# A change to a kernel

A Trainium2 kernel in raw Bass. Each change is traced through the code before it is run; then its result is given, and at the end why.

## The inputs

From the reference program:

~~~python
D_MODEL = 1024
BATCH = 1
SEQ = 256
DEPTH = 1
D_MIX = D_MODEL
ATTN_HEADS = 8
HEAD_DIM = 64
D_ATTN = ATTN_HEADS * HEAD_DIM
CONV_GROUPS = 8
D_CONV = D_MIX - D_ATTN
CONV_WIDTH = 3
IDX_HEADS = 8
IDX_DIM = 64
MAX_TOPK = 256
Q_BLOCK = 128
PEER_HEADS = 8
PEER_KEYS = 128
PEER_EXPERTS = PEER_KEYS * PEER_KEYS
PEER_HALF = 128
PEER_QDIM = 2 * PEER_HALF
PEER_TOPK = 16
EPS = 1e-6
SPLITS = [D_ATTN, D_ATTN, D_ATTN, D_CONV, D_CONV, D_CONV, IDX_HEADS * IDX_DIM, IDX_DIM, IDX_HEADS]
D_IN = sum(SPLITS)
DEPTH_2 = 2
N_Q_HEADS = 8
N_KV_HEADS = 2
ATTN_WIDTH = N_Q_HEADS * HEAD_DIM
KV_WIDTH = N_KV_HEADS * HEAD_DIM
WINDOW = 128
ATTN_BLOCK = 128
GMLP_GROUPS = 4
GMLP_GROUP_DIM = 128
GMLP_WIDTH = GMLP_GROUPS * GMLP_GROUP_DIM
CHUNK = 128
SPLITS_2 = (ATTN_WIDTH, KV_WIDTH, KV_WIDTH, ATTN_WIDTH,
          GMLP_WIDTH, GMLP_WIDTH, GMLP_WIDTH, D_MODEL, D_MODEL)
IN_WIDTH = sum(SPLITS_2)
ALPHA = (2 * DEPTH_2) ** 0.25
BETA = (8 * DEPTH_2) ** -0.25
LN_EPS = 1e-5
def setup_inputs(seed=0):
    out = dict(first_inputs(seed))
    for name, value in second_inputs(seed + 1).items():
        if name != "x":
            out[name + "_2"] = value
    return out
def setup_inputs(seed=0):
    import zlib
    import numpy as np
    out = dict(_drawn_inputs(seed))
    spreads = {}
    factors = {'norm2_w': 3.552,
     'q_norm_w': 8.0,
     'k_norm_w': 8.0,
     'conv_b': 8.0,
     'attn_out_norm_w': 4.049,
     'conv_out_norm_w': 4.512,
     'b_in_2': 8.0,
     'attn_sinks_2': 58.396,
     'gmlp_ln_g_2': 64.0,
     'gmlp_ln_b_2': 64.0,
     'b_spatial_2': 29.177,
     'b_out_2': 3.041}
    for name, (base, spread) in spreads.items():
        noise = np.random.default_rng([zlib.crc32(name.encode()), seed]).standard_normal(out[name].shape)
        drawn = base * np.exp(spread * noise) if base else spread * noise
        out[name] = __import__('jax').numpy.asarray(drawn.astype(out[name].dtype))
    for name, factor in factors.items():
        out[name] = (out[name] * factor).astype(out[name].dtype)
    return out
~~~

## The kernel

This version passes the check below. Parts that the changes do not touch are left out, as marked.

~~~python
from collections import namedtuple
from contextlib import ExitStack
import concourse.bass as bass
from concourse import mybir
ALU = mybir.AluOpType
ACT = mybir.ActivationFunctionType
AX = mybir.AxisListType.X
F32 = mybir.dt.float32
F32R = mybir.dt.float32r
I32 = mybir.dt.int32
U32 = mybir.dt.uint32
P = 128
T = 256
NT = T // P
D = 1024
KC = D // P
HEADS, DH = 8, 64
HC = HEADS * DH // P
TOPK = 64
IDX_SCALE = (64 ** -0.5) * (8 ** -0.5)
ATT_SCALE = DH ** -0.5
EXPERT_HEADS, KEYS, PICKS = 8, 128, 16
LAYERS = 2
ALPHA = (2 * LAYERS) ** 0.25
RMS_EPS, LN_EPS = 1e-6, 1e-5
LOW = -3.0e38
MASKED = -1.0e30
RING = 4
PRING = 4
WUNIT = KC * 256
WPIECE = KC * P
ADA_RING = 5
ADA_TILES = 6 * D // P
ROWS = 8
N1W, N2W, B_ADA, CONV_W, CONV_B, ATT_W, CNV_W, Q_W, K_W, COLS = 0, 8, 16, 64, 76, 80, 84, 88, 89, 90
BQ, BK, BUG, BZG, BZA, BGA, BGG, BOUT, LNG, LNB, LCOLS = 0, 4, 5, 9, 13, 17, 25, 33, 41, 49, 57
RV, RVG, RSP, LROWS = 0, 128, 640, 1152
def halves(name, n=512, chunks=KC, width=256):
    return [(name, at, min(width, n - at), chunks) for at in range(0, n, width)]
# ... lines 40 to 43 left out
MIX_UNITS = len(UNITS_1)
# ... lines 45 to 50 left out
def pieces(units):
    out, place = [], 0
    for n, (name, at, width, chunks) in enumerate(units):
        for j in range(width // P):
            out.append(Piece(n, j * P, chunks, place))
            place += 1
        place += name == "idx"
    return out, -(-place // PRING) * PRING
ADA_AFTER = {3: range(16, 21), 6: (21, 22), 7: (23, 24), 8: (25, 26), 9: (27, 28), 18: range(29, 45), 22: range(45, 48)}
PIECES_1, SPAN_1 = pieces(UNITS_1[:MIX_UNITS])
PIECES_2, SPAN_2 = pieces(UNITS_2)
LO_1 = "p" * 21 + "d" * 16
HI_2 = "p" * 4 + "a" * 10 + "p" * 8 + "a" * 40
LO_2 = "d" * 38 + "p" * 20 + "d" * 4
assert len(LO_1) == len(PIECES_1) and len(LO_2) == len(PIECES_2)
def starts(units):
    at = [0]
    for _, _, width, chunks in units:
        at.append(at[-1] + width * chunks)
    return at
AT_1, AT_2 = starts(UNITS_1), starts(UNITS_2)
EARLY_HEADS = (4, 6, 8)
ROUTE_STEPS = 24
LAYER_STEPS = 32
assert N2 % RING == 0
def head1(h):
    return 2 * (h % 4) + h // 4
class Chain:
    def __init__(self, eng, sem, spare=None):
        self.eng, self.sem, self.base, self.n, self.spare = eng, sem, 0, 0, spare
    def mark(self, ins):
        self.n += 1
        ins.then_inc(self.sem, 1)
    def wait(self, back=0):
        self.eng.wait_ge(self.sem, self.base + self.n - back)
        if self.spare is not None:
            self.eng.sem_inc(self.spare)
    def link(self, ins):
        self.mark(ins)
        self.wait()
    def enter(self, i, per):
        self.start = self.base + self.n
        self.base, self.n, self.per = i * per + self.start, 0, per
    def leave(self, trips):
        assert self.n == self.per, (self.n, self.per)
        self.base, self.n, self.spare = self.start + trips * self.per, 0, None
def build(nc, a, out):
    ctx = ExitStack()
    with ctx:
        def sb(name, shape, dt=F32):
            return ctx.enter_context(nc.sbuf_tensor(name, shape, dt))
        def sem(name):
            return ctx.enter_context(nc.semaphore(name))
        wring = sb("wring", [P, RING, WUNIT])
        whi = sb("whi", [P, PRING, WPIECE], F32R)
        wlo = sb("wlo", [P, PRING, WPIECE], F32R)
        xh = sb("xh", [P, KC, T], F32R)
        xl = sb("xl", [P, KC, T], F32R)
        rows = sb("rows", [P, 2 * ROWS, D])
        xT = sb("xT", [P, KC, T])
# ... lines 111 to 119 left out
        eps = sb("eps", [P, 2])
# ... lines 121 to 127 left out
        ssum = sb("ssum", [P, NT, HEADS])
        ssink = sb("ssink", [P, NT, HEADS])
# ... lines 130 to 133 left out
        mv = sb("mv", [P, NT, 2])
        flat = rows[:, :, :].rearrange("p r d -> p (r d)")
        class Area:
            def __init__(self, ap, at=0):
                self.ap, self.at = ap, at
            def take(self, n):
                self.at += n
                assert self.at <= self.ap.shape[1]
                return self.ap[:, self.at - n:self.at]
# ... lines 143 to 201 left out
        ug = r4.take(HC * T).rearrange("p (c t) -> p c t", t=T)
        zg = r4.take(HC * T).rearrange("p (c t) -> p c t", t=T)
        ytok2 = r4.take(NT * 512).rearrange("p (n f) -> p n f", n=NT)
        sgg = p2[:, 0:KC * T].rearrange("p (c t) -> p c t", t=T)
        brow = r4.take(LAYERS * LROWS)[0:1].rearrange("o (l n) -> o l n", l=LAYERS)
        ya2T = qT
# ... lines 208 to 215 left out
        def full(ap):
            return ap.bitcast(F32)
        pj = ctx.enter_context(nc.psum_tensor("pj", [P, 2, 512], F32))
        aux = ctx.enter_context(nc.psum_tensor("aux", [P, 6, 512], F32))
# ... lines 220 to 233 left out
        proj = sem("proj")
# ... lines 235 to 237 left out
        xh_ready, x_split = sem("xh_ready"), sem("x_split")
        y_hi, y_split, merged_hi, merged_split = sem("y_hi"), sem("y_split"), sem("merged_hi"), sem("merged_split")
# ... lines 240 to 245 left out
        def at(l, per, k):
            return k if l is None else l * per + k
# ... lines 248 to 250 left out
        att2 = {s: sem(f"att2_{s}") for s in names}
# ... lines 252 to 260 left out
        peer_out, peer_turned, x_ready = sem("peer_out"), sem("peer_turned"), sem("x_ready")
        bias_iota, bias_lin, bias_ready = sem("bias_iota"), sem("bias_lin"), sem("bias_ready")
        vn_ready, vn_std, vn_stat = sem("vn_ready"), sem("vn_std"), sem("vn_stat")
# ... lines 264 to 274 left out
        def seats(banks):
            out, m = [], 0
            for b, n in enumerate(banks):
                out += [(b, j, m, m + n) for j in range(n)]
                m += n
            return out
        SEATS_1, SEATS_2 = seats(BANKS_1), seats(BANKS_2)
        assert len(SEATS_1) == M1 and len(SEATS_2) == M2
        def chunk_out(m, l=None, width=T):
            b, j, _, _ = (SEATS_1 if l is None else SEATS_2)[m]
            return pj[:, b % 2, j * T:j * T + width]
        def chunk_wait(eng, m, l=None):
            if l is None:
                eng.wait_ge(proj, SEATS_1[m][3])
            else:
                eng.wait_ge(proj, l * M2 + (M1 + SEATS_2[m][3]))
        def done(units, token_major):
            n, out = 0, []
            for name, at, width, _ in units:
                for j in range(width // P):
                    if name not in token_major:
                        n += 1
                        out.append(n)
                    else:
                        n += NT if at and j == 0 else 0
                        out.append(n if at else n + 1)
                n += name == "idx"
            return out
# ... lines 303 to 306 left out
        A2, D2 = OWN_2.count("a"), OWN_2.count("d")
        def bank_free(pe, m, l=None):
            own, at_ = (OWN_1, SEATS_1) if l is None else (OWN_2, SEATS_2)
            b, j, first, _ = at_[m]
            if j == 0 and b >= 2:
                last = at_[first - 1][2]
                who = own[last - 1]
                n = own[:last].count(who)
                taken_ = {"a": taken_act, "d": taken_dve}[who]
                if l is None:
                    pe.wait_ge(taken_, n)
                else:
                    pe.wait_ge(taken_, l * {"a": A2, "d": D2}[who] + {"a": A1, "d": D1}[who] + n)
        def w_wait(eng, n, l=None):
            if l is None:
                eng.wait_ge(w_loaded[n % RING], 16 * (n // RING + 1))
            else:
                eng.wait_ge(w_loaded[(N1 + n) % RING], l * (16 * N2 // RING) + 16 * ((N1 + n) // RING + 1))
        def w_slot(n, l=None):
            _, _, width, chunks = (UNITS_1 if l is None else UNITS_2)[n]
            s = n % RING if l is None else (N1 + n) % RING
            return wring[:, s, 0:chunks * width].rearrange("p (k n) -> p k n", n=width)
        def parts(n, l=None):
            piece = (PIECES_1 if l is None else PIECES_2)[n]
            return [z[:, piece.place % PRING, 0:piece.chunks * P].rearrange("p (k n) -> p k n", n=P) for z in (whi, wlo)]
        def part_pairs(n):
            def at_(k, l):
                s = (PIECES_1 if l is None else PIECES_2)[n].place % PRING
                return [z[:, s:s + 2, k * P:(k + 1) * P] for z in (whi, wlo)]
            return at_
        def piece_of_unit(n, l=None):
            piece = (PIECES_1 if l is None else PIECES_2)[n]
            return w_slot(piece.unit, l)[:, :, piece.column:piece.column + P]
        def split_hi(eng, n, l=None):
            plan, span = (PIECES_1, 0) if l is None else (PIECES_2, SPAN_2)
            if plan[n].column == 0:
                w_wait(eng, plan[n].unit, l)
            before = [k for k, z in enumerate(plan) if z.place <= plan[n].place - PRING]
            if before:
                if l is None:
                    eng.wait_ge(proj, DONE_1[before[-1]])
                else:
                    eng.wait_ge(proj, l * M2 + (M1 + DONE_2[before[-1]]))
            elif l is not None:
                last = [k for k, z in enumerate(plan) if z.place <= plan[n].place - PRING + span][-1]
                eng.wait_ge(proj, l * M2 + (M1 + DONE_2[last] - M2))
            if l is None or HI_2[n] == "a":
                nc.scalar.copy(parts(n, l)[0], piece_of_unit(n, l)).then_inc(w_hi["a"], 1)
            else:
                eng.sem_inc(pool_spare)
                eng.tensor_copy(parts(n, l)[0], piece_of_unit(n, l)).then_inc(w_hi["p"], 1)
        def split_lo(eng, who, n, l=None):
            assert (LO_1 if l is None else LO_2)[n] == who
            if l is None:
                eng.wait_ge(w_hi["a"], n + 1)
            else:
                by = HI_2[n]
                eng.wait_ge(w_hi[by], l * HI_2.count(by) + ((len(LO_1) if by == "a" else 0) + HI_2[:n + 1].count(by)))
            hi, lo = parts(n, l)
            eng.tensor_tensor(lo, piece_of_unit(n, l), full(hi), ALU.subtract).then_inc(w_lo[who], 1)
        def split_wait(eng, n, l=None):
            if l is None:
                eng.wait_ge(w_lo[LO_1[n]], LO_1[:n + 1].count(LO_1[n]))
            else:
                who = LO_2[n]
                eng.wait_ge(w_lo[who], l * LO_2.count(who) + (LO_1.count(who) + LO_2[:n + 1].count(who)))
        def last_piece(u, plan):
            return max(n for n, z in enumerate(plan) if z.unit == u)
        def q1(h, t):
            return qn[64 * (h // 4):64 * (h // 4) + 64, h % 4, t * P:(t + 1) * P]
        def k1(h, s):
            return kn[64 * (h // 4):64 * (h // 4) + 64, h % 4, 0:s]
        def q2(h, t):
            return qT[64 * (h // 4):64 * (h // 4) + 64, h % 4, t * P:(t + 1) * P]
        def k2(h, s):
            return kT[64 * (h // 4):64 * (h // 4) + 64, 0:s]
        def probs(buf, t, h):
            s = (t + 1) * P
            return buf[t][:, h * s:(h + 1) * s]
        def probs_T(buf, t, s):
            return buf[t][:, s * HEADS * P:(s + 1) * HEADS * P].rearrange("p (h q) -> p h q", q=P)
        def logit_bank(t, h):
            return aux[:, h // 4, (h % 4) * P:(h % 4 + 1) * P] if t == 0 else \
                aux[:, 2 + h // 2, (h % 2) * T:(h % 2 + 1) * T]
        block = ctx.enter_context(nc.Block())
        @block.sync
        def _(sp):
            sp.dma_start(xT[:, :, :], a["xT"].rearrange("c p t -> p c t")).then_inc(x_loaded, 16)
            def load_ada(n):
                if n >= ADA_RING:
                    sp.wait_ge(ada_used, n - ADA_RING + 1)
                sp.dma_start(ada[:, n % ADA_RING, :], a["w_ada"][n]).then_inc(ada_loaded[n % ADA_RING], 16)
            for n in range(2 * KC):
                load_ada(n)
            for n, (name, at, width, chunks) in enumerate(UNITS_1):
                if n >= RING:
                    was = n - RING
                    if was < MIX_UNITS:
                        split_wait(sp, last_piece(was, PIECES_1))
                        if UNITS_1[was][0] == "idx":
                            sp.wait_ge(proj, DONE_1[last_piece(was, PIECES_1)] + 1)
                    elif UNITS_1[was][0] == "wq":
                        sp.wait_ge(queries, UNITS_1[was][1] // P + 2)
                    else:
                        sp.wait_ge(expert_scores, UNITS_1[was][1] // (2 * KEYS) + 2)
                sp.dma_start(wring[:, n % RING, 0:width * chunks], a["w1"][:, AT_1[n]:AT_1[n + 1]]).then_inc(w_loaded[n % RING], 16)
                for k in ADA_AFTER.get(n, ()):
                    load_ada(k)
            sp.wait_ge(queries, 2 * EXPERT_HEADS)
            sp.wait_ge(expert_scores, EXPERT_HEADS)
            with sp.Fori(0, LAYERS) as l:
                for n, (name, at, width, chunks) in enumerate(UNITS_2):
                    slot = (N1 + n) % RING
                    if n >= RING:
                        split_wait(sp, last_piece(n - RING, PIECES_2), l)
                    else:
                        k = last_piece(n - RING + N2, PIECES_2)
                        who = LO_2[k]
                        sp.wait_ge(w_lo[who], l * LO_2.count(who) + (LO_1.count(who) - LO_2[k + 1:].count(who)))
                    sp.dma_start(wring[:, slot, 0:width * chunks],
                                 a["w2"][bass.ds(l, 1), :, AT_2[n]:AT_2[n + 1]].rearrange("o p n -> (o p) n")).then_inc(w_loaded[slot], 16)
            sp.wait_ge(x_ready, KC * (1 + LAYERS))
            sp.dma_start(out.rearrange("c p t -> p c t"), xT[:, :, :]).then_inc(stored, 16)
            sp.wait_ge(stored, 16)
        @block.gpsimd
        def _(pool):
            chain = Chain(pool, pool_chain)
            spare = pool_spare
            pool.memset(eps[:, 0:1], RMS_EPS).then_inc(const_ready, 1)
            pool.memset(eps[:, 1:2], LN_EPS).then_inc(const_ready, 1)
            pool.memset(ones[:, :], 1.0).then_inc(const_ready, 1)
            pool.memset(zeros[:, 0:1], 0.0).then_inc(u_used, ROWS)
# ... lines 439 to 482 left out
                                          base=P, pattern=[[0, HEADS], [-1, T]], channel_multiplier=1))
            pool.affine_select(out=bias8[:, :, :], in_=bias8[:, :, :], compare_op=ALU.is_ge, fill=MASKED,
                               base=-1, pattern=[[0, HEADS], [1, T]], channel_multiplier=-1).then_inc(bias_ready, 1)
            with pool.Fori(0, LAYERS) as l:
                for n in range(PRING):
                    split_hi(pool, n, l)
                pool.wait_ge(x_ready, l * KC + KC)
                pool.wait_ge(taken_dve, l * D2 + D1)
                pool.sem_inc(spare)
                for c in range(KC):
                    ins = pool.tensor_scalar(xb[:, c, :], xT[:, c, :], ALPHA, None, ALU.mult)
                    ins.then_inc(xb_ready, 1)
                for n in range(14, 22):
                    split_hi(pool, n, l)
                for n in range(38, 58):
                    split_lo(pool, "p", n, l)
        @block.scalar
        def _(act):
            chain = Chain(act, act_chain)
            act.dma_start(cbc, a["c"].partition_broadcast(P).rearrange("p o d -> p (o d)")).then_inc(c_loaded, 16)
            act.dma_start(cols[:, :], a["cols"]).then_inc(cols_loaded, 16)
            act.wait_ge(c_loaded, 16)
            nc.scalar.activation(cbc, cbc, ACT.Silu).then_inc(c_silu, 1)
            act.wait_ge(x_loaded, 16)
            for c in range(KC):
                nc.scalar.activation(sq[:, c, :], xT[:, c, :], ACT.Square).then_inc(squares, 1)
            act.wait_ge(const_ready, 2)
            act.wait_ge(sums, 1)
            nc.scalar.activation(rstd[:, :], aux[:, 0, 0:T], ACT.Sqrt, bias=eps[:, 0:1], scale=1.0 / D).then_inc(std_ready, 1)
            rounded = [0]
            def round_to(n, l=None):
                for k in range(rounded[0], n):
                    if l is None or HI_2[k] == "a":
                        split_hi(act, k, l)
                rounded[0] = n
            round_to(2)
            for c in range(KC):
                act.wait_ge(h_scaled, c + 1)
                nc.scalar.activation(xh[:, c, :], hT[:, c, :], ACT.Identity, bias=mod[:, c:c + 1])
                nc.scalar.activation(hT[:, c, :], hT[:, c, :], ACT.Identity, bias=mod[:, c:c + 1]).then_inc(h_ready, 1)
            round_to(PRING)
            act.dma_start(wsT[:, :, :], a["wsT"].rearrange("g s t -> s g t")).then_inc(par_loaded, 16)
# ... lines 525 to 528 left out
            def take(dst, func=ACT.Copy, l=None, width=T, sq_to=None, **kw):
                m = taken[0]
                taken[0] += 1
                chunk_wait(act, m, l)
                if sq_to is not None:
                    nc.scalar.activation(sq_to, chunk_out(m, l, width), ACT.Square).then_inc(qk_sq, 1)
                nc.scalar.activation(dst, chunk_out(m, l, width), func, **kw).then_inc(taken_act, 1)
# ... lines 536 to 554 left out
            def qk_root(n):
                for b in range(2):
                    act.wait_ge(qk_sum, 2 * n + b + 1)
                    nc.scalar.activation(sq[:, 4 * n + 2 * b:4 * n + 2 * b + 2, :].rearrange("p c t -> p (c t)"),
                                         aux[:, 2 * n + b, :], ACT.Sqrt, bias=eps[:, 0:1], scale=1.0 / DH).then_inc(qk_std, 1)
            qk_root(0)
            for t in range(NT):
# ... lines 562 to 568 left out
            def exps(s, buf, t, l=None):
                act.wait_ge(s["negmax"], at(l, NT, t + 1))
                for h in range(HEADS):
                    nc.scalar.activation(probs(buf, t, h), probs(buf, t, h), ACT.Exp, bias=smax[:, t, h:h + 1],
                                         accum_out=ssum[:, t, h:h + 1]).then_inc(s["probs"], 1)
            def p_out(s, buf, t, l=None):
                for k in range(t + 1):
                    for hh in range(2):
                        b = 2 * t + 2 * k + hh
                        act.wait_ge(s["p_turned"], at(l, 6, b + 1))
                        nc.scalar.copy(probs_T(buf, t, k)[:, 4 * hh:4 * hh + 4, :].rearrange("p h q -> p (h q)"), aux[:, b, :]) \
                            .then_inc(s["p_out"], 1)
# ... lines 581 to 599 left out
            act.wait_ge(conv_sum, 1)
            nc.scalar.activation(rstd[:, :], aux[:, 4, 0:T], ACT.Sqrt, bias=eps[:, 0:1], scale=1.0 / 512).then_inc(conv_std, 1)
            for t in range(NT):
                ts = slice(t * P, (t + 1) * P)
# ... lines 604 to 607 left out
                act.wait_ge(att1["y_done"], (t + 1) * HC)
                nc.scalar.copy(xh[:, 0:HC, ts], yaT[:, :, ts]).then_inc(mix_hi, 1)
            for c in range(HC):
                act.wait_ge(conv_done, c + 1)
                nc.scalar.copy(xh[:, HC + c, :], cc[:, c, :]).then_inc(mix_hi, 1)
            for c in range(KC):
                act.wait_ge(taken_dve, c + 1)
                nc.scalar.activation(sq[:, c, :], xT[:, c, :], ACT.Square).then_inc(squares, 1)
                if c in (1, 3):
                    round_to(c + 34)
            act.wait_ge(sums, 2)
            nc.scalar.activation(rstd[:, :], aux[:, 5, 0:T], ACT.Sqrt, bias=eps[:, 0:1], scale=1.0 / D).then_inc(std_ready, 1)
            for c in range(KC):
                act.wait_ge(h_scaled, KC + c + 1)
                nc.scalar.activation(hT[:, c, :], hT[:, c, :], ACT.Identity, bias=mod[:, 3 * KC + c:3 * KC + c + 1]).then_inc(h_ready, 1)
            def next_head(g):
                nc.scalar.copy(s_cur[:, :, :].rearrange("p s k -> p (s k)"),
                               s_all[:, bass.ds(g, 1), :].rearrange("p o k -> p (o k)")).then_inc(s_taken, 1)
            def scored(lo, hi):
                for h in range(lo, hi):
                    for s in range(2):
                        act.wait_ge(queries, 2 * h + s + 1)
                        if h >= 2:
                            act.wait_ge(expert_scores, h - 1)
                        nc.scalar.copy(pq[:, h % 2, s, :], aux[:, 4 + s, 0:T]).then_inc(queries_out, 1)
                    act.wait_ge(expert_scores, h + 1)
                    nc.scalar.copy(s_all[:, h::EXPERT_HEADS, :], aux[:, h % 2, :].rearrange("p (n k) -> p n k", n=NT)).then_inc(scores_out, 1)
            def gates(t, par, i, last=False):
                g = t * EXPERT_HEADS + par
                act.wait_ge(routed, 2 * i + (g + 1))
                nc.scalar.activation(gate, top, ACT.Exp, bias=negtop, accum_out=gate_sum).then_inc(gate_exp, 1)
                if not last:
                    next_head(2 * i + (g + 1))
                act.wait_ge(u_used, i * (2 * PICKS) + ((g + 1) * PICKS + ROWS))
                nc.scalar.activation(act_dots, dots, ACT.Gelu_apprx_tanh).then_inc(dots_act, 1)
            def sums_out(t):
                act.wait_ge(v_used, (t + 1) * EXPERT_HEADS * PICKS + ROWS)
                if t:
                    act.wait_ge(peer_turned, 2 * t)
                for b in range(2):
                    nc.scalar.copy(peer_tok[:, b * 512:(b + 1) * 512], aux[:, 2 + 2 * t + b, :]).then_inc(peer_out, 1)
            scored(0, 1)
            act.wait_ge(scores_out, 1)
# ... lines 651 to 661 left out
            sums_out(0)
            with act.Fori(0, EXPERT_HEADS // 2 - 1) as i:
                for par in range(2):
                    gates(1, par, i)
            for par in range(2):
                gates(1, par, EXPERT_HEADS // 2 - 1, last=par == 1)
            act.wait_ge(s_taken, NT * EXPERT_HEADS)
            act.dma_start(lnv.rearrange("p l k f -> p (l k f)"),
                          a["lnv"].partition_broadcast(P).rearrange("p o d -> p (o d)")).then_inc(late_loaded, 16)
            sums_out(1)
            act.wait_ge(u_used, NT * EXPERT_HEADS * PICKS + ROWS)
            act.dma_start(brow.rearrange("o l n -> o (l n)"), a["brow"]).then_inc(late_loaded, 16)
            with act.Fori(0, LAYERS) as l:
                taken[0] = 0
                def col(n):
                    return lcol[:, bass.ds(l, 1), n:n + 1].rearrange("p o n -> p (o n)")
                rounded[0] = PRING
                for c in range(KC):
                    act.wait_ge(x_ready, l * KC + (c + 1))
                    nc.scalar.copy(xh[:, c, :], xT[:, c, :]).then_inc(xh_ready, 1)
                for c in range(4):
                    take(qT[:, c, :], ACT.Identity, l, bias=col(BQ + c))
                    if c % 2:
                        round_to(c + 5, l)
                take(kT, ACT.Identity, l, bias=col(BK))
                round_to(9, l)
                take(v2[:, :, :].rearrange("p n f -> p (n f)"), ACT.Copy, l)
                round_to(10, l)
                for t in range(NT):
                    take(vg[:, t, :], ACT.Gelu, l, width=512)
                    round_to(12 + 2 * t, l)
                for c in range(4):
                    take(ug[:, c, :], ACT.Gelu, l, bias=col(BUG + c))
                    if c % 2:
                        round_to(c + 15, l)
                for t in range(NT):
                    exps(att2, p2_buf, t, l)
                for t in range(NT):
                    act.wait_ge(att2["sink_in"], l * NT + (t + 1))
                    nc.scalar.activation(ssink[:, t, :], ssink[:, t, :], ACT.Exp).then_inc(att2["sink_exp"], 1)
                for t in range(NT):
                    act.wait_ge(vn_stat, l * NT + (t + 1))
                    nc.scalar.activation(mv[:, t, 1:2], mv[:, t, 1:2], ACT.Sqrt, bias=eps[:, 1:2]).then_inc(vn_std, 1)
                for c in range(4):
                    take(zg[:, c, :], ACT.Silu, l, bias=col(BZG + c))
                    if c % 2:
                        round_to(c + 19, l)
                for t in range(NT):
                    p_out(att2, pt2_buf, t, l)
                for c in range(4):
                    take(za[:, c, :], ACT.Silu, l, bias=col(BZA + c))
                    if c % 2:
                        round_to(c + 23, l)
                for c in range(KC):
                    take(sga[:, c, :], ACT.Sigmoid, l, bias=col(BGA + c))
                    if c % 2:
                        round_to(c + 27, l)
                for c in range(KC):
                    take(sgg[:, c, :], ACT.Sigmoid, l, bias=col(BGG + c))
                    if c % 2:
                        round_to(c + 35, l)
                act.wait_ge(att2["y_done"], l * NT + NT)
                act.wait_ge(yg_ready, l * NT + NT)
                for c in range(2 * HC):
                    nc.scalar.copy(xh[:, c, :], (ya2T if c < HC else ug)[:, c % HC, :]).then_inc(y_hi, 1)
                for n in range(44, 52, 2):
                    round_to(n, l)
                for c in range(KC):
                    if c % 2 == 0:
                        round_to(52 + c, l)
                    if c < HC:
                        act.wait_ge(gated, l * KC + (c + 1))
                        nc.scalar.copy(xh[:, c, :], sga[:, c, :]).then_inc(merged_hi, 1)
                for c in range(HC, KC):
                    act.wait_ge(gated, l * KC + (c + 1))
                    nc.scalar.copy(xh[:, c, :], sga[:, c, :]).then_inc(merged_hi, 1)
                nc.scalar.activation(warm[:, :], eps[:, 0:1], ACT.Sqrt)
                round_to(60, l)
                round_to(62, l)
                for c in range(KC):
                    act.wait_ge(centred, l * KC + (c + 1))
                    nc.scalar.activation(sq2[:, c, :], res[:, c, :], ACT.Square).then_inc(centred_sq, 1)
                act.wait_ge(variances, l + 1)
                nc.scalar.activation(rstd[:, :], aux[:, 1, 0:T], ACT.Sqrt, bias=eps[:, 1:2]).then_inc(ln_std, 1)
                for c in range(KC):
                    act.wait_ge(ln_scaled, l * KC + (c + 1))
                    nc.scalar.activation(xT[:, c, :], res[:, c, :], ACT.Identity, bias=col(LNB + c)).then_inc(x_ready, 1)
        @block.tensor
        def _(pe):
            mm = nc.tensor.matmul
            chunk = [0]
            tile = [0]
            def next_unit(l=None):
                n = tile[0]
                tile[0] += 1
                w_wait(pe, n, l)
                return w_slot(n, l)
            def next_unit():
                n = tile[0]
                tile[0] += 1
                w_wait(pe, n)
                return w_slot(n)
            piece = [0]
            def next_pieces(n, l=None):
                first = piece[0]
                piece[0] += n
                for k in range(first, first + n):
                    split_wait(pe, k, l)
                return first
            def by_parts(o, w, x, start=True, stop=True):
                mm(o, w[0], x[0], start=start, stop=False)
                mm(o, w[0], x[1], start=False, stop=False)
                return mm(o, w[1], x[0], start=False, stop=stop)
            def input_parts(ready, count, at=0):
                seen = set()
                def chunk_parts(k):
                    if k not in seen:
                        pe.wait_ge(ready, count(k))
                        seen.add(k)
                    return xh[:, at + k, :], xl[:, at + k, :]
                return chunk_parts
            def whole(x, n, l=None):
                for _ in range(n):
                    hi, lo = parts(next_pieces(1, l), l)
                    chunks = hi.shape[1]
                    m = chunk[0]
                    chunk[0] += 1
                    bank_free(pe, m, l)
                    for k in range(chunks):
                        ins = by_parts(chunk_out(m, l), (hi[:, k, :], lo[:, k, :]), x(k), k == 0, k == chunks - 1)
                    ins.then_inc(proj, 1)
            def token_major(x, bias=None, l=None):
                m = chunk[0]
                chunk[0] += NT
# ... lines 796 to 835 left out
            def qk_sums(n):
                pe.wait_ge(qk_sq, 4 * n + 4)
                pe.wait_ge(idx_relu, 2 + 2 * n)
                for b in range(2):
                    mm(aux[:, 2 * n + b, :], blk[:, :], sq[:, 4 * n + 2 * b:4 * n + 2 * b + 2, :].rearrange("p c t -> p (c t)"),
                       start=True, stop=True).then_inc(qk_sum, 1)
# ... lines 842 to 845 left out
            def logits(s, q, k, l=None):
                for t in range(NT):
                    for h in range(HEADS):
                        ins = mm(logit_bank(t, h), q(h, t), k(h, (t + 1) * P), start=True, stop=True)
                        if h % (4 >> t) == (4 >> t) - 1:
                            ins.then_inc(s["logits"], 1)
            def turn_p(s, buf, l=None):
                for t in range(NT):
                    pe.wait_ge(s["probs"], at(l, NT * HEADS, (t + 1) * HEADS))
                    for k in range(t + 1):
                        for h in range(HEADS):
                            b = 2 * t + 2 * k + h // 4
                            ins = nc.tensor.transpose(aux[:, b, (h % 4) * P:(h % 4 + 1) * P], probs(buf, t, h)[:, k * P:(k + 1) * P], ident[:, :])
                            if h % 4 == 3:
                                ins.then_inc(s["p_turned"], 1)
            def sum_v(s, buf, v, l=None):
                for t in range(NT):
                    pe.wait_ge(s["p_out"], at(l, 6, 2 if t == 0 else 6))
                    for h in range(HEADS):
                        for k in range(t + 1):
                            ins = mm(aux[:, t, h * DH:(h + 1) * DH], probs_T(buf, t, k)[:, h, :], v(h, k), start=(k == 0), stop=(k == t))
                    ins.then_inc(s["summed"], 1)
            def turn_y(s, y, l=None):
                for t in range(NT):
                    pe.wait_ge(s["y_ready"], at(l, NT, t + 1))
                    for c in range(HC):
                        ins = nc.tensor.transpose(aux[:, 2 + t, c * P:(c + 1) * P], y[:, t, c * P:(c + 1) * P], ident[:, :])
                    ins.then_inc(s["y_turned"], 1)
# ... lines 874 to 892 left out
            def turn_h2(t):
                for c in range(KC):
                    ins = nc.tensor.transpose(h2_tok[t][:, c * P:(c + 1) * P], hT[:, c, t * P:(t + 1) * P], ident[:, :])
                ins.then_inc(h2_turned, 1)
# ... lines 897 to 916 left out
            def zero_sums(t):
                for b in range(2):
                    mm(aux[:, 2 + 2 * t + b, :], zeros[:, :], hT[:, 0:2, :].rearrange("p c t -> p (c t)"),
                       start=True, stop=False, skip_group_check=True)
            def sum_rows(t, par, i):
                g = t * EXPERT_HEADS + par
                pe.wait_ge(diag_ready, 2 * i + (g + 1))
                for j in range(PICKS):
                    pe.wait_ge(v_loaded[j % ROWS], i * 64 + 16 * (2 * g + j // ROWS + 1))
                    for b in range(2):
                        ins = mm(aux[:, 2 + 2 * t + b, :], diag[:, j, :], rows[:, ROWS + j % ROWS, b * 512:(b + 1) * 512],
                                 start=False, stop=False, skip_group_check=True)
                    ins.then_inc(v_used, 1)
            def turn_sums(t):
                for b in range(2):
                    pe.wait_ge(peer_out, 2 * t + b + 1)
                    for c in range(4):
                        ins = nc.tensor.transpose(h2_tok[t][:, (4 * b + c) * P:(4 * b + c + 1) * P],
                                                  peer_tok[:, (4 * b + c) * P:(4 * b + c + 1) * P], ident[:, :])
                    ins.then_inc(peer_turned, 1)
# ... lines 937 to 959 left out
                def bias_row(n, width):
                    return brow[:, bass.ds(l, 1), n:n + width].rearrange("o l n -> o (l n)")
# ... lines 962 to 1008 left out
        def _(dve):
# ... lines 1010 to 1012 left out
            def ada_dots(lo, hi):
                for n in range(lo, hi):
                    dve.wait_ge(ada_loaded[n % ADA_RING], 16 * (n // ADA_RING + 1))
                    tile = ada[:, n % ADA_RING, :]
                    v.tensor_tensor_reduce(tile, tile, cbc, 1.0, 0.0, ALU.mult, ALU.add, mod[:, n:n + 1]).then_inc(ada_used, 1)
            def ada_bias(lo, hi):
                dve.wait_ge(ada_used, hi)
                chain.link(v.tensor_tensor(mod[:, lo:hi], mod[:, lo:hi], cols[:, B_ADA + lo:B_ADA + hi], ALU.add))
            def ada_tiles(lo, hi):
                ada_dots(lo, hi)
                ada_bias(lo, hi)
            def part(n):
                return mod[:, n * KC:(n + 1) * KC]
            def norm(n, weight, scale):
                chain.link(v.tensor_scalar(gain[:, :], part(scale), 1.0, None, ALU.add))
                chain.link(v.tensor_tensor(gain[:, :], gain[:, :], cols[:, weight:weight + KC], ALU.mult))
                dve.wait_ge(std_ready, n + 1)
                chain.link(v.reciprocal(rstd[:, :], rstd[:, :]))
                for c in range(KC):
                    v.scalar_tensor_tensor(hT[:, c, :], xT[:, c, :], gain[:, c:c + 1], rstd[:, :], ALU.mult, ALU.mult).then_inc(h_scaled, 1)
# ... lines 1033 to 1075 left out
            def mask_logits(s, buf, bias, t, l=None):
                for h in range(HEADS):
                    dve.wait_ge(s["logits"], at(l, 6, 2 * t + h // (4 >> t) + 1))
                    if l is not None:
                        dve.sem_inc(spare)
                    chain.mark(v.tensor_tensor_reduce(probs(buf, t, h), logit_bank(t, h), bias(t, h), ATT_SCALE, LOW,
                                                      ALU.add, ALU.max, smax[:, t, h:h + 1]))
                chain.wait()
            lowered = [LO_1.count("p")]
            def low_to(n, l=None):
                for k in range(lowered[0], n):
                    split_lo(dve, "d", k, l)
                lowered[0] = n
# ... lines 1089 to 1095 left out
            def over_sums(s, y, t, l=None):
                chain.link(v.reciprocal(ssum[:, t, :], ssum[:, t, :]))
                dve.wait_ge(s["summed"], at(l, NT, t + 1))
                return v.tensor_tensor(y[:, t, :].rearrange("p (h d) -> p h d", d=DH),
                                       aux[:, t, :].rearrange("p (h d) -> p h d", d=DH),
                                       ssum[:, t, :].unsqueeze(2).broadcast_to([P, HEADS, DH]), ALU.mult)
# ... lines 1102 to 1126 left out
                v.tensor_scalar(ytok[:, t, :], ytok[:, t, :], ystat[:, t, 1:2], None, ALU.mult).then_inc(att1["y_ready"], 1)
# ... lines 1128 to 1141 left out
            for c in range(KC):
                if c in (2, 4):
                    low_to(33 + c)
                m = M1 - KC + c
                chunk_wait(dve, m)
                v.scalar_tensor_tensor(xT[:, c, :], chunk_out(m), mod[:, 2 * KC + c:2 * KC + c + 1], xT[:, c, :], ALU.mult, ALU.add) \
                    .then_inc(taken_dve, 1)
# ... lines 1149 to 1153 left out
            def flat2(ap):
                return ap.rearrange("p s k -> p (s k)")
# ... lines 1156 to 1169 left out
            def route(par, i, g):
# ... lines 1171 to 1184 left out
                chain.link(v.tensor_reduce(flat2(picked), rows_, AX, ALU.add))
                v.scalar_tensor_tensor(expert[par], picked[:, 0, :], float(KEYS), picked[:, 1, :], ALU.mult, ALU.add).then_inc(routed, 1)
            for t in range(NT):
                dve.wait_ge(h2_turned, t + 1)
                with dve.Fori(0, EXPERT_HEADS // 2) as i:
                    chain.enter(i, 2 * ROUTE_STEPS)
                    chain.spare = spare
                    for par in range(2):
                        g = t * EXPERT_HEADS + par
                        route(par, i, g)
                        for j in range(PICKS):
                            dve.wait_ge(u_loaded[j % ROWS], i * 64 + 16 * (2 * g + j // ROWS + 1))
                            row = rows[:, j % ROWS, :]
                            v.tensor_tensor_reduce(row, row, h2_tok[t], 1.0, 0.0, ALU.mult, ALU.add, dots[:, j:j + 1]).then_inc(u_used, 1)
                        dve.wait_ge(gate_exp, 2 * i + (g + 1))
                        chain.link(v.reciprocal(gate_inv, gate_sum))
# ... lines 1201 to 1206 left out
            def join(t, b):
                dve.wait_ge(peer_turned, 2 * t + b + 1)
                for c in range(4 * b, 4 * b + 4):
                    x = xT[:, c, t * P:(t + 1) * P]
                    ins = v.scalar_tensor_tensor(x, h2_tok[t][:, c * P:(c + 1) * P], mod[:, 5 * KC + c:5 * KC + c + 1], x, ALU.mult, ALU.add)
                    if t:
                        ins.then_inc(x_ready, 1)
            for b in range(2):
                join(0, b)
# ... lines 1216 to 1219 left out
                join(1, b)
            with dve.Fori(0, LAYERS) as l:
                chain.enter(l, LAYER_STEPS)
                chain.spare = spare
                def taken(n):
                    dve.wait_ge(taken_act, l * A2 + (A1 + n))
                def col(n):
                    return lcol[:, bass.ds(l, 1), n:n + 1].rearrange("p o n -> p (o n)")
                lowered[0] = 0
                def merged_low(c):
                    dve.wait_ge(merged_hi, l * KC + (c + 1))
                    v.tensor_tensor(xl[:, c, :], sga[:, c, :], full(xh[:, c, :]), ALU.subtract).then_inc(merged_split, 1)
                low_to(2, l)
                for c in range(KC):
                    dve.wait_ge(xh_ready, l * KC + (c + 1))
                    v.tensor_tensor(xl[:, c, :], xT[:, c, :], full(xh[:, c, :]), ALU.subtract).then_inc(x_split, 1)
                low_to(12, l)
                for t in range(NT):
                    taken(6 + t + 1)
                    chain.link(v.bn_stats(bn[:, t, :], vg[:, t, :]))
                    v.bn_aggr(mv[:, t, :], bn[:, t, :]).then_inc(vn_stat, 1)
                low_to(14, l)
                dve.wait_ge(bias_ready, 1)
                for t in range(NT):
                    mask_logits(att2, p2_buf, lambda t, h: bias8[:, h, (NT - 1 - t) * P:], t, l)
                    sk = sink[:, bass.ds(l, 1), :].rearrange("p o h -> p (o h)")
                    chain.link(v.tensor_tensor(smax[:, t, :], smax[:, t, :], sk, ALU.max))
                    v.tensor_scalar(smax[:, t, :], smax[:, t, :], -1.0, None, ALU.mult).then_inc(att2["negmax"], 1)
                    dve.wait_ge(att2["negmax"], l * NT + (t + 1))
                    v.tensor_tensor(ssink[:, t, :], smax[:, t, :], sk, ALU.add).then_inc(att2["sink_in"], 1)
                    low_to(16 + 2 * t, l)
                for t in range(NT):
                    dve.wait_ge(vn_std, l * NT + (t + 1))
                    chain.link(v.reciprocal(mv[:, t, 1:2], mv[:, t, 1:2]))
                    chain.link(v.tensor_scalar(vg[:, t, :], vg[:, t, :], mv[:, t, 0:1], mv[:, t, 1:2], ALU.subtract, ALU.mult))
                    chain.link(v.tensor_tensor(vg[:, t, :], vg[:, t, :], lnv[:, bass.ds(l, 1), 0, :].rearrange("p o f -> p (o f)"), ALU.mult))
                    v.tensor_tensor(vg[:, t, :], vg[:, t, :], lnv[:, bass.ds(l, 1), 1, :].rearrange("p o f -> p (o f)"), ALU.add) \
                        .then_inc(vn_ready, 1)
                low_to(26, l)
                for t in range(NT):
                    dve.wait_ge(att2["sink_exp"], l * NT + (t + 1))
                    chain.link(v.tensor_tensor(ssum[:, t, :], ssum[:, t, :], ssink[:, t, :], ALU.add))
                    over_sums(att2, ytok2, t, l).then_inc(att2["y_ready"], 1)
                low_to(28, l)
                taken(8 + 8)
                chain.link(v.tensor_tensor(ug.rearrange("p c t -> p (c t)"), ug.rearrange("p c t -> p (c t)"), zg.rearrange("p c t -> p (c t)"), ALU.mult))
                low_to(32, l)
                taken(8 + 12)
                for t in range(NT):
                    ts = slice(t * P, (t + 1) * P)
                    dve.wait_ge(att2["y_turned"], l * NT + (t + 1))
                    v.tensor_tensor(ya2T[:, :, ts], aux[:, 2 + t, :].rearrange("p (c q) -> p c q", q=P), za[:, :, ts], ALU.mult) \
                        .then_inc(att2["y_done"], 1)
                for t in range(NT):
                    ts = slice(t * P, (t + 1) * P)
                    dve.wait_ge(mixed, l * NT + (t + 1))
# ... lines 1276 to 1278 left out
                for c in range(2 * HC):
                    dve.wait_ge(y_hi, l * 2 * HC + (c + 1))
                    v.tensor_tensor(xl[:, c, :], (ya2T if c < HC else ug)[:, c % HC, :], full(xh[:, c, :]), ALU.subtract).then_inc(y_split, 1)
                taken(A2)
                for c in range(2 * KC):
                    m = A2 + c
                    chunk_wait(dve, m, l)
                    gate_ = (sga if c < KC else sgg)[:, c % KC, :]
                    v.tensor_tensor(gate_, chunk_out(m, l), gate_, ALU.mult).then_inc(taken_dve, 1)
                    if c >= KC:
                        dve.wait_ge(taken_dve, l * D2 + (D1 + c + 1))
                        v.tensor_tensor(sga[:, c % KC, :], sga[:, c % KC, :], gate_, ALU.add).then_inc(gated, 1)
                    if KC + 2 <= c < KC + 2 + HC:
                        merged_low(c - KC - 2)
# ... lines 1293 to 1295 left out
                for c in range(KC):
# ... lines 1297 to 1299 left out
                    dve.wait_ge(xb_ready, l * KC + (c + 1))
                    chunk_wait(dve, m, l)
                    v.scalar_tensor_tensor(res[:, c, :], chunk_out(m, l), col(BOUT + c), xb[:, c, :], ALU.add, ALU.add).then_inc(taken_dve, 1)
                dve.wait_ge(means, l + 1)
                for c in range(KC):
# ... lines 1305 to 1307 left out
                for c in range(KC):
                    v.scalar_tensor_tensor(res[:, c, :], res[:, c, :], col(LNG + c), rstd[:, :], ALU.mult, ALU.mult).then_inc(ln_scaled, 1)
            chain.leave(LAYERS)
def kernel(**inputs):
# ... lines 1312 to 1314 left out
    x = {k: np.ascontiguousarray(z) for k, z in inputs.items()}
    def units(plan, w):
        out = []
        for name, at, width, chunks in plan:
            z = w[name][:, at:at + width]
            out.append(z.reshape(chunks, P, width).transpose(1, 0, 2).reshape(P, chunks * width))
        return np.concatenate(out, 1)
    def col(z):
        return z.reshape(-1, P).T
    w_in = x["w_in"]
# ... lines 1325 to 1330 left out
    def cut(z, n, width):
        return z[..., at2[n]:at2[n] + width]
# ... lines 1333 to 1358 left out
    for name, z in arrays.items():
        arrays[name] = z = np.ascontiguousarray(z)
        aps[name] = nc.dram_tensor("in_" + name, z.shape, mybir.dt.from_np(z.dtype), kind="ExternalInput").ap()
    out = nc.dram_tensor("out_T", (KC, P, T), F32, kind="ExternalOutput").ap()
# ... lines 1363 to 1366 left out
~~~

## The check

Each version is built for the chip and then run in the instruction-level simulator with its race detector on. The run must end, and the outputs must be finite and agree with the reference within bounds. A version can fail by a data race, a semaphore race, a deadlock, NaN or inf, wrong values, a read of memory that it has not written, or a refusal by the build. The simulator fills memory that was never written with NaN and refuses most reads of bytes that still belong to an earlier tile.

## Change 1, to the kernel above

~~~diff
--- before.py
+++ after.py
@@ -60,7 +60,7 @@
 PIECES_1, SPAN_1 = pieces(UNITS_1[:MIX_UNITS])
 PIECES_2, SPAN_2 = pieces(UNITS_2)
 LO_1 = "p" * 21 + "d" * 16
-HI_2 = "p" * 4 + "a" * 10 + "p" * 8 + "a" * 40
+HI_2 = "p" * 4 + "a" * 10 + "pa" * 4 + "a" * 40
 LO_2 = "d" * 38 + "p" * 20 + "d" * 4
 assert len(LO_1) == len(PIECES_1) and len(LO_2) == len(PIECES_2)
 def starts(units):
@@ -492,7 +492,7 @@
                 for c in range(KC):
                     ins = pool.tensor_scalar(xb[:, c, :], xT[:, c, :], ALPHA, None, ALU.mult)
                     ins.then_inc(xb_ready, 1)
-                for n in range(14, 22):
+                for n in range(14, 22, 2):
                     split_hi(pool, n, l)
                 for n in range(38, 58):
                     split_lo(pool, "p", n, l)
@@ -671,14 +671,16 @@
             sums_out(1)
             act.wait_ge(u_used, NT * EXPERT_HEADS * PICKS + ROWS)
             act.dma_start(brow.rearrange("o l n -> o (l n)"), a["brow"]).then_inc(late_loaded, 16)
+            def input_hi(l):
+                for c in range(KC):
+                    act.wait_ge(x_ready, l * KC + (c + 1))
+                    nc.scalar.copy(xh[:, c, :], xT[:, c, :]).then_inc(xh_ready, 1)
+            input_hi(0)
             with act.Fori(0, LAYERS) as l:
                 taken[0] = 0
                 def col(n):
                     return lcol[:, bass.ds(l, 1), n:n + 1].rearrange("p o n -> p (o n)")
                 rounded[0] = PRING
-                for c in range(KC):
-                    act.wait_ge(x_ready, l * KC + (c + 1))
-                    nc.scalar.copy(xh[:, c, :], xT[:, c, :]).then_inc(xh_ready, 1)
                 for c in range(4):
                     take(qT[:, c, :], ACT.Identity, l, bias=col(BQ + c))
                     if c % 2:
@@ -699,9 +701,6 @@
                 for t in range(NT):
                     act.wait_ge(att2["sink_in"], l * NT + (t + 1))
                     nc.scalar.activation(ssink[:, t, :], ssink[:, t, :], ACT.Exp).then_inc(att2["sink_exp"], 1)
-                for t in range(NT):
-                    act.wait_ge(vn_stat, l * NT + (t + 1))
-                    nc.scalar.activation(mv[:, t, 1:2], mv[:, t, 1:2], ACT.Sqrt, bias=eps[:, 1:2]).then_inc(vn_std, 1)
                 for c in range(4):
                     take(zg[:, c, :], ACT.Silu, l, bias=col(BZG + c))
                     if c % 2:
@@ -712,19 +711,28 @@
                     take(za[:, c, :], ACT.Silu, l, bias=col(BZA + c))
                     if c % 2:
                         round_to(c + 23, l)
+                for t in range(NT):
+                    act.wait_ge(vn_stat, l * NT + (t + 1))
+                    nc.scalar.activation(mv[:, t, 1:2], mv[:, t, 1:2], ACT.Sqrt, bias=eps[:, 1:2]).then_inc(vn_std, 1)
                 for c in range(KC):
                     take(sga[:, c, :], ACT.Sigmoid, l, bias=col(BGA + c))
                     if c % 2:
                         round_to(c + 27, l)
-                for c in range(KC):
+                for c in range(KC - 2):
                     take(sgg[:, c, :], ACT.Sigmoid, l, bias=col(BGG + c))
                     if c % 2:
                         round_to(c + 35, l)
                 act.wait_ge(att2["y_done"], l * NT + NT)
+                chunk_wait(act, A2 - 1, l)
+                for c in range(HC):
+                    nc.scalar.copy(xh[:, c, :], ya2T[:, c, :]).then_inc(y_hi, 1)
+                for c in range(KC - 2, KC):
+                    take(sgg[:, c, :], ACT.Sigmoid, l, bias=col(BGG + c))
+                round_to(44, l)
                 act.wait_ge(yg_ready, l * NT + NT)
-                for c in range(2 * HC):
-                    nc.scalar.copy(xh[:, c, :], (ya2T if c < HC else ug)[:, c % HC, :]).then_inc(y_hi, 1)
-                for n in range(44, 52, 2):
+                for c in range(HC):
+                    nc.scalar.copy(xh[:, HC + c, :], ug[:, c, :]).then_inc(y_hi, 1)
+                for n in range(46, 52, 2):
                     round_to(n, l)
                 for c in range(KC):
                     if c % 2 == 0:
@@ -746,6 +754,7 @@
                 for c in range(KC):
                     act.wait_ge(ln_scaled, l * KC + (c + 1))
                     nc.scalar.activation(xT[:, c, :], res[:, c, :], ACT.Identity, bias=col(LNB + c)).then_inc(x_ready, 1)
+                input_hi(l + 1)
         @block.tensor
         def _(pe):
             mm = nc.tensor.matmul
@@ -1229,7 +1238,7 @@
                 def merged_low(c):
                     dve.wait_ge(merged_hi, l * KC + (c + 1))
                     v.tensor_tensor(xl[:, c, :], sga[:, c, :], full(xh[:, c, :]), ALU.subtract).then_inc(merged_split, 1)
-                low_to(2, l)
+                low_to(1, l)
                 for c in range(KC):
                     dve.wait_ge(xh_ready, l * KC + (c + 1))
                     v.tensor_tensor(xl[:, c, :], xT[:, c, :], full(xh[:, c, :]), ALU.subtract).then_inc(x_split, 1)
@@ -1248,6 +1257,12 @@
                     dve.wait_ge(att2["negmax"], l * NT + (t + 1))
                     v.tensor_tensor(ssink[:, t, :], smax[:, t, :], sk, ALU.add).then_inc(att2["sink_in"], 1)
                     low_to(16 + 2 * t, l)
+                low_to(26, l)
+                for t in range(NT):
+                    dve.wait_ge(att2["sink_exp"], l * NT + (t + 1))
+                    chain.link(v.tensor_tensor(ssum[:, t, :], ssum[:, t, :], ssink[:, t, :], ALU.add))
+                    over_sums(att2, ytok2, t, l).then_inc(att2["y_ready"], 1)
+                low_to(28, l)
                 for t in range(NT):
                     dve.wait_ge(vn_std, l * NT + (t + 1))
                     chain.link(v.reciprocal(mv[:, t, 1:2], mv[:, t, 1:2]))
@@ -1255,12 +1270,6 @@
                     chain.link(v.tensor_tensor(vg[:, t, :], vg[:, t, :], lnv[:, bass.ds(l, 1), 0, :].rearrange("p o f -> p (o f)"), ALU.mult))
                     v.tensor_tensor(vg[:, t, :], vg[:, t, :], lnv[:, bass.ds(l, 1), 1, :].rearrange("p o f -> p (o f)"), ALU.add) \
                         .then_inc(vn_ready, 1)
-                low_to(26, l)
-                for t in range(NT):
-                    dve.wait_ge(att2["sink_exp"], l * NT + (t + 1))
-                    chain.link(v.tensor_tensor(ssum[:, t, :], ssum[:, t, :], ssink[:, t, :], ALU.add))
-                    over_sums(att2, ytok2, t, l).then_inc(att2["y_ready"], 1)
-                low_to(28, l)
                 taken(8 + 8)
                 chain.link(v.tensor_tensor(ug.rearrange("p c t -> p (c t)"), ug.rearrange("p c t -> p (c t)"), zg.rearrange("p c t -> p (c t)"), ALU.mult))
                 low_to(32, l)
~~~

### Trace

1. Hunks in order.
 - `HI_2`: positions 14 to 21 go from eight "p" to "pa" four times. Touches `whi`, `wring`, `w_hi["p"]`, `w_hi["a"]`.
 - Pool: `range(14, 22)` becomes `range(14, 22, 2)`.
 - Scalar: the `xh` copy from `xT` becomes `input_hi`, called once before the loop and at the end of each trip. Touches `xh`, `x_ready`, `xh_ready`.
 - Scalar: the `vn_stat`/`vn_std` Sqrt on `mv` moves from before the zg takes to after the za takes.
 - Scalar: the sgg loop stops at 6. Then come the `y_done` wait, `chunk_wait(act, A2 - 1, l)`, four `y_hi` copies, two takes, `round_to(44, l)`, the `yg_ready` wait and four more copies.
 - Vector: `low_to(2, l)` becomes `low_to(1, l)`. The `sink_exp`/`y_ready` block moves ahead of the `vn_std` block.

2. Lengths and counts. `HI_2` is 4 + 10 + 8 + 40 = 62, as `LO_2` is 38 + 20 + 4 = 62. The "p" positions are 0 to 3, 14, 16, 18 and 20. Pool splits 0 to 3 and 14, 16, 18, 20, which is 8 per layer. Scalar skips "p" in `round_to` and does the other 54. `split_lo` waits on `l * HI_2.count(by)` plus a prefix count, so both totals follow the string. The counts agree.

3. Every "a" piece is reached in order. `round_to` runs 6, 8, 9, 10, 12, 14, 16, 18, 20, 22, 24, 26, 28 to 34, 36, 38, 40, then 44, 46, 48, 50, 52 and on to 62. No piece is skipped, and 40 to 43 now come in one call.

4. Who waits for the weight load under the new split? `split_hi` has `if plan[n].column == 0: w_wait(eng, plan[n].unit, l)`. The second piece of a 256-wide unit has column 128 and issues no wait on `w_loaded`. It depends on the same engine having split the first piece. Before the change, Pool did all of 14 to 21, so 14 covered 15.

5. Which columns do 14 to 21 have? The `UNITS_2` lines are left out. The takes give q 4 pieces, k 1, v 1, vg 4 (two token-major tiles of width 512), ug 4, zg 4 and za 4. So zg is pieces 14 to 17 and za 18 to 21. `halves` cuts 512 columns into units of 256, and `pieces` gives them columns 0 and 128. The count ahead of zg is 14, which is even whether k and v are one unit or two. Pieces 14, 16, 18 and 20 therefore have column 0 and stay on Pool. Pieces 15, 17, 19 and 21 have column 128 and go to Scalar.

6. Scalar at piece 15, l = 0. The call is `round_to(16, l)`, after the second ug take. `split_hi(act, 15, l)` skips `w_wait` and waits `proj` for the piece at place 11. It then runs `nc.scalar.copy(parts(n, l)[0], piece_of_unit(n, l))`, which reads `wring` columns 128 to 255 of zg's first unit. The writer is the sync queue's `sp.dma_start(wring[:, slot, ...]).then_inc(w_loaded[slot], 16)`.

7. Could another wait order that DMA before the read?
 - The `proj` wait covers pieces up to 11, whose units are earlier loads. Each unit has its own load into one of 4 slots, and the completion of one says nothing about a later one. The Trainium skill on DMA says that DMAs are not ordered with each other, and that only the full semaphore increment shows the data has landed.
 - Scalar's own earlier `w_wait` calls end with piece 12's unit, in another slot.
 - Pool's wait for piece 14 is passed on through `w_hi["p"]` to Vector's `split_lo`, then through `w_lo` to TensorE's piece 14, then to `proj`. Scalar sees that only after piece 15 is split.
 - Sync's wait before issuing this load orders its start, not its end.
 None closes it.

8. The other three pieces. Piece 17, at `round_to(18, l)`, waits `proj` for piece 13; its unit is first proven loaded by piece 16. Piece 19, at `round_to(20, l)` after two zg takes, knows pieces 14 and 15 are done, not 18. Piece 21, at `round_to(22, l)`, knows up to 17, not 20. All four reads in both layers have no edge from their load. Piece 22 has column 0 and is waited for again.

9. `whi` slots for the alternate split. Piece 15 overwrites the slot of piece 11 after the `proj` wait, and Pool's 14 uses a different slot. Their order does not matter.

10. `input_hi(l + 1)` overwrites `xh` at the layer's end. TensorE's last reads of `xh` feed the `res` chunks, Vector waits for those, and `ln_scaled` follows. Vector's `merged_low` reads are earlier on Vector. The self-wait `x_ready >= (l+1)*8 + c + 1` follows 8 increments from `join` and this trip's 8. The extra 8 `xh_ready` increments at the end only exceed later thresholds. This closes.

11. Early `y_hi` copies into `xh[:, 0:HC]`. `chunk_wait(act, A2 - 1, l)` is for chunk 35, the last with the layer input, so TensorE is finished with the old contents. Chunks 34 and 35 need the bank of 30 and 31 freed, and Scalar has taken up to 33. `y_done` needs `taken(8 + 12)`, already given. No cycle appears in the printed lines.

12. The moved Sqrt. Vector's `vn_std` wait now needs Scalar past the za takes, for which pieces up to 21 suffice; Vector has done `low_to(28, l)` by then. Scalar's `p_out` needs only TensorE's transposes. Where TensorE waits for `vn_ready` is left out, so a cycle there is neither shown nor excluded. The chain still makes the same number of marks per trip, so `LAYER_STEPS` holds.

13. `low_to(1, l)`: piece 1 is lowered in `low_to(12, l)` after the `xl` loop. That loop waits only for `xh_ready`, which Scalar gives without piece 1. This closes.

14. Weighing. The counts and buffer reuse hold. The unordered reads of `wring` by Scalar at 15, 17, 19 and 21 exist on every schedule, even if the load usually lands in time, and the race detector looks for exactly that. The unseen TensorE order is only a possible hang. The forecast is a data race between the weight DMA and Scalar's copy of piece 15 in the first layer.

Verdict before the run: it fails with a data race (chance of passing: 5 in 100).

### Result

The version failed with a data race.

~~~text
RaceCondition: Single-core race (core 0)
READ(wring) without proper synchronization with prior op WRITE(wring) that updates w_loaded3 to 160, but this READ only waited on w_loaded3 >= 144. The prior op is SDMA packets on HWDGE queue of SP (qSPDynamicHW) engines 0,1,2,3,4,5,6,7,8,9,10,11,12,13,14,15 (#88 on engine 0).
Prior Instruction I-285 :  SP DMACopy out=[dt.float32@wring_set+6144:[[8192, 128], [1, 2048]], R64[SP_bcreg0_lo:SP_bcreg0_hi]] in=[dt.float32@in_w2_set:R[SP_tmp_283][[55296, 128], [1, 2048]], R64[SP_bcreg0_lo:SP_bcreg0_hi]] queue=qSPDynamicHW mode=Copy oob_is_err=True cce_op=AluOpType.bypass single_packet=False ant_dge_precooked=True  update:S[w_loaded3]+=16
Current Instruction I-2167 : ACT TensorCopy wait:S[proj]>=R[Activation_tmp_2148] out=[dt.float32r@whi_set+3072:[[4096, 128], [1, 1024]]] in=[dt.float32@wring_set+6272:[[8192, 128], [256, 8], [1, 128]]]  update:S[w_hi_act]++1
~~~

## Trying a fix

Steps 4 to 8 found this fault. The DMA brings w_loaded3 to 160; the ACT TensorCopy at wring_set+6272, likely piece 15, waited on proj and had seen only 144. Where another engine splits a unit's first piece, the engine that splits the second needs a wait for the load or for something ordered after it, also at 17, 19 and 21.

~~~diff
--- before.py
+++ after.py
@@ -340,5 +340,5 @@
         def split_hi(eng, n, l=None):
             plan, span = (PIECES_1, 0) if l is None else (PIECES_2, SPAN_2)
-            if plan[n].column == 0:
+            if plan[n].column == 0 or (l is not None and HI_2[n] != HI_2[n - 1]):
                 w_wait(eng, plan[n].unit, l)
             before = [k for k, z in enumerate(plan) if z.place <= plan[n].place - PRING]
~~~

Pieces 15, 17, 19 and 21 now wait on Scalar for their unit's full load count, in both layers, and no semaphore increment is added. The loads depend on lowering of earlier pieces, which Scalar's proj waits already imply, so no new cycle shows. The slot's next load follows the lowering of these pieces, hence the new waits. The remaining risk is a hang over the moved Sqrt and vn_ready against the unseen TensorE order; it weighs moderately. Chance of passing: 85 in 100.

The patched version passed the check.

The run confirms the cure at the reported read; the patched version was not run on a chip. The added wait asks for the load that pieces 15, 17, 19 and 21 read, and no part of the change is given up. That their columns are 128 rests on the left-out `UNITS_2`, as does the forecast's account of the loads. No run tested the moved Sqrt or the early copies alone, so neither is proven separately.

## Why change 1 failed

An engine may skip its own load wait only where something already orders it after that load. In the kernel before the change, Pool split all of 14 to 21 in order, so its wait for the first piece of a unit covered the second. The Trainium skill on DMA gives the rule behind the wait: only the full increment shows that the data landed. A chip could read stale weights if the load were late; not run.

The trace in hindsight. The forecast was right. Step 4 decided it by reading the column guard, and steps 6 and 7 followed it to piece 15 with no edge from the load.

Step 5 derived the unit columns from the takes because `UNITS_2` is left out; the second-half offset in the message supports it. Steps 10 and 11 rested partly on left-out matmul and bank lines, and step 12 left open where TensorE waits for `vn_ready`. The patched version keeps the moved Sqrt and the early copies and its run ended, so no hang shows there in the simulator. The unordered reads at 17, 19 and 21 are covered by the same added wait; no message names them.

To carry over. When alternate pieces of one loaded unit move to another engine, check that the receiving engine waits for the load or for something ordered after it, especially where a guard issues the load wait only for the unit's first piece.
